# A change to a kernel

A Trainium2 kernel in Tile. Each change is traced through the code before it is run; then its result is given, and at the end why.

## The inputs

From the reference program:

~~~python
D_MODEL = 1024
BATCH = 1
SEQ = 1024
DEPTH = 1
DEC_BATCH = 8
DEC_SEQ = 4
PAST_LEN = 4096
PAGE_SIZE = 128
ATTN_WIDTH = D_MODEL // 2
HEAD_DIM = 64
N_HEADS = ATTN_WIDTH // HEAD_DIM
N_KV_HEADS = 2
GROUP = N_HEADS // N_KV_HEADS
KV_WIDTH = N_KV_HEADS * HEAD_DIM
WINDOW = 128
POOL_WIDTH = D_MODEL - ATTN_WIDTH
POOL_WINDOWS = (2, 4, 8, 16)
N_POOL_GROUPS = len(POOL_WINDOWS)
POOL_GROUP_WIDTH = POOL_WIDTH // N_POOL_GROUPS
POOL_STATE = max(POOL_WINDOWS) - 1
IN_WIDTH = ATTN_WIDTH + 2 * KV_WIDTH + POOL_WIDTH
MIX_WIDTH = ATTN_WIDTH + POOL_WIDTH
D_FF = ((8 * D_MODEL + 3 * 256 - 1) // (3 * 256)) * 256
PLE_DIM = 256
EPS = 1e-6
kernel_name = "hymba_pool_swa_sink_decoder_step"
_drawn_inputs = setup_inputs
def setup_inputs(seed: int = 0) -> dict:
    key = jax.random.key(seed)
    ks = jax.random.split(key, 24)
    f32 = jnp.float32
    def nrm(k, shape, scale):
        return jax.random.normal(k, shape, f32) * scale
    def gain(k, shape):
        return 1.0 + 0.1 * jax.random.normal(k, shape, f32)
    return {
        "x_prompt": nrm(ks[0], (BATCH, SEQ, D_MODEL), 1.0),
        "x_sample": nrm(ks[1], (DEC_BATCH, DEC_SEQ, D_MODEL), 1.0),
        "p_prompt": nrm(ks[2], (DEPTH, BATCH, SEQ, PLE_DIM), 1.0),
        "p_sample": nrm(ks[3], (DEPTH, DEC_BATCH, DEC_SEQ, PLE_DIM), 1.0),
        "cache_k": nrm(ks[4], (DEPTH, DEC_BATCH, WINDOW, N_KV_HEADS, HEAD_DIM), 1.0),
        "cache_v": nrm(ks[5], (DEPTH, DEC_BATCH, WINDOW, N_KV_HEADS, HEAD_DIM), 1.0),
        "state_pool": nrm(ks[6], (DEPTH, DEC_BATCH, POOL_STATE, POOL_WIDTH), 1.0),
        "norm_mix_pre": gain(ks[7], (DEPTH, D_MODEL)),
        "norm_mix_post": gain(ks[8], (DEPTH, D_MODEL)),
        "norm_ffn_pre": gain(ks[9], (DEPTH, D_MODEL)),
        "norm_ffn_post": gain(ks[10], (DEPTH, D_MODEL)),
        "w_in": nrm(ks[11], (DEPTH, D_MODEL, IN_WIDTH), D_MODEL ** -0.5),
        "w_out": nrm(ks[12], (DEPTH, MIX_WIDTH, D_MODEL), MIX_WIDTH ** -0.5),
        "attn_sinks": nrm(ks[13], (DEPTH, N_HEADS), 0.5),
        "w_pool": nrm(ks[14], (DEPTH, N_POOL_GROUPS, POOL_GROUP_WIDTH, POOL_GROUP_WIDTH), POOL_GROUP_WIDTH ** -0.5),
        "pool_scale": gain(ks[15], (DEPTH, POOL_WIDTH)),
        "w_gate": nrm(ks[16], (DEPTH, D_MODEL, D_FF), D_MODEL ** -0.5),
        "w_up": nrm(ks[17], (DEPTH, D_MODEL, D_FF), D_MODEL ** -0.5),
        "w_down": nrm(ks[18], (DEPTH, D_FF, D_MODEL), D_FF ** -0.5),
        "w_ple": nrm(ks[19], (DEPTH, PLE_DIM, D_MODEL), PLE_DIM ** -0.5),
        "w_ple_gate": nrm(ks[20], (DEPTH, D_MODEL, D_MODEL), D_MODEL ** -0.5),
    }
def setup_inputs(seed=0):
    import zlib
    import numpy as np
    out = dict(_drawn_inputs(seed))
    spreads = {}
    factors = {'attn_sinks': 8.0}
    for name, (base, spread) in spreads.items():
        noise = np.random.default_rng([zlib.crc32(name.encode()), seed]).standard_normal(out[name].shape)
        drawn = base * np.exp(spread * noise) if base else spread * noise
        out[name] = __import__('jax').numpy.asarray(drawn.astype(out[name].dtype))
    for name, factor in factors.items():
        out[name] = (out[name] * factor).astype(out[name].dtype)
    return out
~~~

## The kernel

This version passes the check below. Parts that the changes do not touch are left out, as marked.

~~~python
from contextlib import ExitStack
import numpy as np
import concourse.bass as bass
import concourse.tile as tile
from concourse import mybir
from concourse._compat import with_exitstack
from concourse.masks import make_identity
F32 = mybir.dt.float32
F32R = mybir.dt.float32r
AF = mybir.ActivationFunctionType
ALU = mybir.AluOpType
AX = mybir.AxisListType
P = 128
D = 1024
KC = D // P
SEQ = 1024
NDEC, DSEQ = 8, 4
T = SEQ + NDEC * DSEQ
G = 3
N = T // G
NS = (N,) * G
OFF = tuple(N * g for g in range(G + 1))
NX = N
TB = 4
WIN = 128
NB = SEQ // WIN
PW = (2, 4, 8, 16)
PST = 15
FFC = 22
SLAB = 2
NSLAB = FFC // SLAB
AHEAD = 5
LOOK = 4
PLE = 256
EPS = 1e-6
NEG = -1.0e30
UPRE = 16
UEXT = PST + DSEQ
ULEN = UPRE + SEQ + NDEC * UEXT
W_PAIRS = 4
W_RAW = 3
WARM = 8
A_SLOTS = 27
@with_exitstack
def trunk_kernel(
    ctx: ExitStack,
    tc: tile.TileContext,
    x,
    p,
    w_in,
    w_out_a,
    w_out_b,
# ... lines 53 to 60 left out
    sink_d,
    masks,
    dmask,
    pfix,
    ck,
# ... lines 66 to 75 left out
):
    nc = tc.nc
    te, ve, se, ge = nc.tensor, nc.vector, nc.scalar, nc.gpsimd
    cpool = ctx.enter_context(tc.tile_pool(name="cpool", bufs=1))
    wpool = ctx.enter_context(tc.tile_pool(name="wpool", bufs=1))
    apool = ctx.enter_context(tc.tile_pool(name="apool", bufs=1))
    spool = ctx.enter_context(tc.tile_pool(name="spool", bufs=2))
    psum = ctx.enter_context(tc.tile_pool(name="psum", bufs=8, space=bass.MemoryType.PSUM))
    dpool = ctx.enter_context(tc.tile_pool(name="dpool", bufs=1, space=bass.MemoryType.DRAM))
    cnt = [0]
    def nm(s):
        cnt[0] += 1
        return f"{s}{cnt[0]}"
    def act_tile(shape, dt=F32, s="a"):
        return apool.tile(shape, dt, tag="a", bufs=A_SLOTS, name=nm(s))
    def half(g, dt=F32, s="h"):
        return act_tile([P, 4, NS[g]], dt, s)
    pinned = [False]
    def mt(out, src):
        ins = te.transpose(out, src, ident)
        if pinned[0]:
            tc.keep_in_program_order(ins)
    def mm(*args, **kw):
        ins = te.matmul(*args, **kw)
        if pinned[0]:
            tc.keep_in_program_order(ins)
    def bank():
        return psum.tile([P, 512], F32, tag="b", name=nm("b"))
    def tmp(n, s="t", dt=F32):
        return spool.tile([P, n], dt, tag="tmp", bufs=6, name=nm(s), padded_shape=[P, NX])
    def const(shape, src=None, s="c", dt=F32):
        t = cpool.tile(shape, dt, name=nm(s))
        if src is not None:
            nc.scalar.dma_start(t, src)
        return t
    gn = const([P, 4, KC], gains)
    psc, skp, skd = const([P, 4]), const([P, 8]), const([P, 2])
    ident = const([P, P])
    make_identity(nc, ident)
    ones = const([P, P])
    ge.memset(ones, 1.0)
    ones_r = const([P, P], dt=F32R)
    ge.tensor_copy(ones_r, ones)
    epst = const([P, 1])
# ... lines 120 to 122 left out
    def fix(ins):
        if fixed[0]:
            tc.keep_in_program_order(ins)
    def split(hi, lo, src):
        fix(se.copy(hi, src))
        fix(ve.tensor_tensor(lo, src, hi.bitcast(F32), op=ALU.subtract))
    raws, pairs = {}, {}
    def w_load(j):
        if j >= len(plan) or j in raws:
            return
        src, shape = plan[j]
        t = wpool.tile(shape, F32, tag="wr", bufs=W_RAW, name=nm("wr"))
        nc.sync.dma_start(t, src)
        raws[j] = t
    def w_tile(shape, s):
        return wpool.tile(shape, F32R, tag="wp", bufs=2 * W_PAIRS, name=nm(s))
    def w_split(j, home=None):
        if j >= len(plan) or j in pairs:
            return
        w_load(j)
        shape = plan[j][1]
        hi, lo = (home(shape, F32R) if home else w_tile(shape, s) for s in ("wh", "wl"))
        split(hi, lo, raws[j])
        pairs[j] = (hi, lo)
    def weights(j, ahead=W_PAIRS - 1):
        for i in range(j, j + ahead + 1):
            w_split(i)
            w_load(i + 1)
        return pairs[j]
    def add_plan(src, shape):
        plan.append((src, shape))
        return len(plan) - 1
    U0 = [add_plan(w_in[6 + c], [P, KC, P]) for c in range(4)]
    WK = add_plan(w_in[0], [P, KC, P])
    WV = add_plan(w_in[1], [P, KC, P])
    WQ = [add_plan(w_in[2 + c], [P, KC, P]) for c in range(4)]
    WOP = [add_plan(w_out_a[1, j], [P, 4, 256]) for j in range(2)]
    WOA, WO = [], []
    for _ in range(2):
        WOA.append([add_plan(w_out_a[0, j], [P, 4, 256]) for j in range(2)])
        WO.append([None] * 4 + [add_plan(w_out_b[m], [P, KC, P]) for m in range(4)])
    WALK = [(s, (2,)) for s in range(AHEAD)]
    WALK += [(s, (0, 1, 2)) for s in range(AHEAD, NSLAB)]
    WALK += [(s, (0, 1)) for s in range(AHEAD)]
    ITEMS = []
    def item(kind, *js):
        ITEMS.append((kind, js))
        return len(ITEMS) - 1
    def direct_item(src, shape):
        return item("direct", add_plan(src, shape))
    WGU, WD = [], []
    for s, gs in WALK:
        pairs_of = []
        for i in range(SLAB):
# ... lines 177 to 183 left out
            if 0 in gs:
                ju = direct_item(w_gu[c, 1], [P, KC, P])
            js = item("sums", ITEMS[jg][1][0], ITEMS[ju][1][0]) if 0 in gs else None
            pairs_of.append((jg, ju, js))
        WGU.append(pairs_of)
        WD.append(None)
    WPE = [[], []]
    def plan_ple(n, m):
        wp = direct_item(w_ple[m // 4], [P, 2, 512]) if m % 4 == 0 else WPE[n][-1][0]
        WPE[n].append((wp, direct_item(w_pg[m], [P, KC, P])))
    FIRST = 1
    for m in range(FIRST):
# ... lines 196 to 199 left out
    PAIRS = ((1, 0), (3, 2), (5, 4), (7, 6))
    W1 = {a: WPE[0][a] if a == KC - 1 else None for a, _ in PAIRS}
    wp1 = WPE[0][-1][0]
    wp0 = None
    for a in (5, 3, 1):
        if a == 3:
            wp0 = item("home", add_plan(w_ple[0], [P, 2, 512]))
        W1[a] = (wp0 if a < 4 else wp1), direct_item(w_pg[a], [P, KC, P])
    W2 = {}
    for a, b in PAIRS:
        ja = ITEMS[W1[a][1]][1][0] if a == 1 else add_plan(w_pg[a], [P, KC, P])
        jb = add_plan(w_pg[b], [P, KC, P])
        if a == 5:
# ... lines 213 to 215 left out
    def need(k, ahead=LOOK):
        for i in range(len(made), min(k + ahead + 1, len(ITEMS))):
            kind, js = ITEMS[i]
            if kind in ("direct", "home"):
                w_split(js[0], act_tile if kind == "home" else None)
                made[i] = pairs[js[0]]
            elif kind == "half":
# ... lines 223 to 225 left out
                split(*made[i], raws[js[0]][:, 4:8, :])
            else:
                for j in js:
                    w_load(j)
# ... lines 230 to 233 left out
        return made[k]
    def gemm(ps, ops, start=True, stop=True):
        last = len(ops) - 1
        for i, (wh, wl, xh, xl) in enumerate(ops):
            mm(ps, wh, xh, start=start and i == 0, stop=False)
            mm(ps, wh, xl, start=False, stop=False)
            mm(ps, wl, xh, start=False, stop=stop and i == last)
    def ops8(w, xs):
        wh, wl = w
        return [
            (wh[:, k, :], wl[:, k, :], xs[k // 4][0][:, k % 4, :], xs[k // 4][1][:, k % 4, :])
            for k in range(KC)
        ]
    def rstd_steps(acc):
        n = acc.shape[1]
        w = n // TB
        sm = bank()
        for i in range(TB):
            mm(sm[:w, i : i + 1], acc[:, i * w : (i + 1) * w], ones[:, 0:1], start=True, stop=True)
        sd = spool.tile([P, TB], F32, tag="sd", name=nm("sd"))
        se.activation(sd[:w], sm[:w, :TB], AF.Sqrt, bias=epst[:w], scale=1.0 / D)
        ve.reciprocal(sd[:w], sd[:w])
        hl = spool.tile([P, 2, TB], F32R, tag="hl", name=nm("hl"))
        ve.tensor_copy(hl[:w, 0], sd[:w])
        ve.tensor_tensor(hl[:w, 1], sd[:w], hl[:w, 0].bitcast(F32), op=ALU.subtract)
        dgs = []
        for h in range(2):
            dg = tmp(n, "dg", F32R)
            ve.tensor_tensor(
                dg[:w].rearrange("p (i k) -> p i k", k=w),
                ident[:w, :w].unsqueeze(1).to_broadcast([w, TB, w]),
                hl[:w, h].bitcast(F32).unsqueeze(2).to_broadcast([w, TB, w]),
                op=ALU.mult,
            )
            dgs.append(dg)
        yield 6, 14
        ps = bank()
        for h in range(2):
            mm(ps[:, :n], ones_r[:w, :], dgs[h][:w], start=h == 0, stop=h == 1)
        return ps[:, :n]
    def acc_tile(g):
        return spool.tile([P, NS[g]], F32, tag=f"acc{g}", bufs=1, name=nm("acc"))
    def sum_halves(sqs, g):
        a, b = sqs
        ve.tensor_tensor(a, a, b, op=ALU.add)
        ve.tensor_tensor(a[:, 0:2, :], a[:, 0:2, :], a[:, 2:4, :], op=ALU.add)
        acc = acc_tile(g)
        ve.tensor_tensor(acc, a[:, 0, :], a[:, 1, :], op=ALU.add)
        return acc
    def bc4(r):
        return r.unsqueeze(1).to_broadcast([P, 4, r.shape[1]])
    def load(dst, src):
        tc.keep_in_program_order(nc.sync.dma_start(dst, src))
    tc.keep_in_program_order(se.activation(const([P, 1]), epst, AF.Sqrt))
    warm = bank()
    for _ in range(WARM):
        te.matmul(warm[:, :P], ones, ones, start=True, stop=True)
    xr = {}
    def x_load(g, h, n=1):
        xr[g, h] = half(g, s="xr")
        for c in range(0, 4, 4 // n):
            cs = slice(c, c + 4 // n)
            k = slice(4 * h + c, 4 * h + c + 4 // n)
            load(xr[g, h][:, cs, :], x[:, k, OFF[g] : OFF[g + 1]])
    xs, acc1, r1 = [[None] * 2 for _ in range(G)], [None] * G, [None] * G
    def x_operand(g, h):
        t = xr[g, h]
        hi, lo = half(g, F32R), half(g, F32R)
        for c in range(4):
            gc = gn[:, 0, 4 * h + c : 4 * h + c + 1]
            fix(se.activation(hi[:, c, :], t[:, c, :], AF.Identity, scale=gc))
            fix(
                ve.scalar_tensor_tensor(
                    lo[:, c, :], t[:, c, :], gc, hi[:, c, :].bitcast(F32), op0=ALU.mult, op1=ALU.subtract
                )
            )
        xs[g][h] = hi, lo
    def x_squares(g):
        sqs = [xr[g, h] for h in range(2)]
        for t in sqs:
            fix(se.activation(t, t, AF.Square))
        acc1[g] = sum_halves(sqs, g)
    def u_load(c, h):
        j = U0[c]
        if h == 0:
            shape = plan[j][1]
            raws[j] = act_tile(shape) if c == 3 else wpool.tile(shape, F32, tag="wr", bufs=W_RAW, name=nm("wr"))
        load(raws[j][:, 4 * h : 4 * h + 4, :], plan[j][0][:, 4 * h : 4 * h + 4, :])
    def u_split(c, h):
        j = U0[c]
        if h == 0:
            pairs[j] = w_tile(plan[j][1], "wh"), w_tile(plan[j][1], "wl")
        split(*(t[:, 4 * h : 4 * h + 4, :] for t in pairs[j]), raws[j][:, 4 * h : 4 * h + 4, :])
# ... lines 327 to 355 left out
    wpl = wpool.tile([P, 4, P], F32, tag="wr", bufs=W_RAW, name="wpl")
    nc.sync.dma_start(wpl, w_pool)
    mixp, mixa = [None] * G, [None] * G
    def mix_tiles(g):
        return half(g, F32R, "mh"), half(g, F32R, "ml")
# ... lines 361 to 369 left out
    def toks(a, g):
        lo, hi = UPRE + OFF[g], UPRE + min(SEQ, OFF[g + 1])
        parts = [(a[:, lo:hi], slice(0, hi - lo))]
        if hi - lo < NS[g]:
            d = a[:, UPRE + SEQ : ULEN].rearrange("p (b t) -> p b t", t=UEXT)
            parts.append((d[:, :, PST:], slice(hi - lo, NS[g])))
        return parts
    def like(a, v):
        return a.rearrange("p (b t) -> p b t", t=DSEQ) if len(v.shape) == 3 else a
# ... lines 379 to 383 left out
    def u_decode(c):
        return us[c][:, UPRE + SEQ : ULEN].rearrange("p (b t) -> p b t", t=UEXT)
    def u_prod(c, g, h):
        if h == 0:
            ups[c, g] = bank()
        ps = ups[c, g][:, : NS[g]]
        wh, wl = pairs[U0[c]]
        xh, xl = xs[g][h]
        for k in range(4):
            mm(ps, wh[:, 4 * h + k, :], xh[:, k, :], start=h == 0 and k == 0, stop=False)
            mm(ps, wh[:, 4 * h + k, :], xl[:, k, :], start=False, stop=False)
        for k in range(4):
            mm(ps, wl[:, 4 * h + k, :], xh[:, k, :], start=False, stop=h == 1 and k == 3)
    def u_evict(c, g):
        for v, cols in toks(us[c], g):
            ve.tensor_tensor(v, like(ups[c, g][:, cols], v), like(r1[g][:, cols], v), op=ALU.mult)
    def u_norm(steps, g):
        try:
            next(steps)
        except StopIteration as e:
            se.copy(acc1[g], e.value)
            r1[g] = acc1[g]
# ... lines 406 to 429 left out
    for c in range(4):
        u_evict(c, 1)
        se.copy(u_decode(c)[:, :, 0:PST], stt[:, c])
    split(wplh, wpll, wpl)
    norms[2] = rstd_steps(acc1[2])
# ... lines 435 to 444 left out
    def u_pool(c):
        ue, dec = us[c], u_decode(c)
        ge.tensor_copy(ppo[:, c, :], ue[:, UPRE + SEQ - PST : UPRE + SEQ])
        ge.tensor_copy(pso[:, c], dec[:, :, DSEQ:UEXT])
        s = ue
        two = [act_tile([P, ULEN]) for _ in range(min(2, c + 1))]
        for sh in range(c + 1):
            k = 1 << sh
            s2 = two[sh % 2]
            lo = 2 * k - 1
            ge.tensor_tensor(s2[:, lo:ULEN], s[:, lo:ULEN], s[:, lo - k : ULEN - k], op=ALU.add)
            s = s2
        ge.tensor_tensor(s[:, UPRE : UPRE + 16], s[:, UPRE : UPRE + 16], pfx[:, c, :], op=ALU.mult)
        for g in range(G):
            if mixp[g] is None:
                mixp[g] = mix_tiles(g)
            hi, lo = mixp[g]
            for (sv, cols), (uv, _) in zip(toks(s, g), toks(ue, g)):
                ve.scalar_tensor_tensor(sv, sv, 1.0 / PW[c], uv, op0=ALU.mult, op1=ALU.subtract)
                split(like(hi[:, c, cols], sv), like(lo[:, c, cols], sv), sv)
    def u_mix(c):
        for g in range(G):
            ps = bank()
            hi, lo = mixp[g][0][:, c, :], mixp[g][1][:, c, :]
            gemm(ps[:, : NS[g]], [(wplh[:, c, :], wpll[:, c, :], hi, lo)])
            gc = psc[:, c : c + 1]
            se.activation(hi, ps[:, : NS[g]], AF.Identity, scale=gc)
            ve.scalar_tensor_tensor(lo, ps[:, : NS[g]], gc, hi.bitcast(F32), op0=ALU.mult, op1=ALU.subtract)
    qkv = [act_tile([P, T]) for i in range(2)]
    for i, j in enumerate([WK, WV, *WQ]):
        w = weights(j)
        if i < 4:
            qkv.append(act_tile([P, T]))
        dst = qkv[i]
        for g in range(G):
            ps = bank()
            gemm(ps[:, : NS[g]], ops8(w, xs[g]))
            ve.tensor_tensor(dst[:, OFF[g] : OFF[g + 1]], ps[:, : NS[g]], r1[g], op=ALU.mult)
        if i < 4:
            u_pool(i)
        if 1 <= i < 5:
            u_mix(i - 1)
    kT, vT, qT = qkv[0], qkv[1], qkv[2:]
    nc.scalar.dma_start(pp_o, ppo)
    nc.scalar.dma_start(ps_o, pso)
    pinned[0] = False
    misc = act_tile([P, 6, P])
    qd, am, vdec = misc[:, 0, :], misc[:, 1:5, :], misc[: NDEC * DSEQ, 5, :]
    for c in range(4):
        n = NDEC * DSEQ
        ge.tensor_copy(qd[:, c * n : (c + 1) * n], qT[c][:, SEQ:])
    ys = [[half(g, s="y"), None] for g in range(G)]
    nc.scalar.dma_start(am, masks)
    nskp, nskd = const([P, 8]), const([P, 2])
    ge.tensor_scalar(nskp, skp, -1.0, None, op0=ALU.mult)
    ge.tensor_scalar(nskd, skd, -1.0, None, op0=ALU.mult)
    vtok = act_tile([P, NB, P])
    for h in range(2):
        ps = bank()
        for i in range(4):
            b = 4 * h + i
            te.transpose(ps[:, i * P : (i + 1) * P], vT[:, b * P : (b + 1) * P], ident)
        se.copy(vtok[:, 4 * h : 4 * h + 4, :], ps.rearrange("p (b c) -> p b c", c=P))
    ps = bank()
    te.transpose(ps[: NDEC * DSEQ, :P], vT[:, SEQ:], ident)
    se.copy(vdec, ps[: NDEC * DSEQ, :P])
    nc.scalar.dma_start(kp_o, kT[:, SEQ - WIN : SEQ])
    nc.scalar.dma_start(vp_o, vtok[:, NB - 1, :])
    def put(o, lo_tok, n):
        v = o[:, : 4 * n].rearrange("p (c t) -> p c t", t=n)
        at = lo_tok
        while at < lo_tok + n:
            g = max(i for i in range(G) if OFF[i] <= at)
            m = min(lo_tok + n, OFF[g + 1]) - at
            if mixa[g] is None:
                mixa[g] = mix_tiles(g)
            hi, lo = mixa[g]
            src = v[:, :, at - lo_tok : at - lo_tok + m]
            dst = slice(at - OFF[g], at - OFF[g] + m)
            se.copy(hi[:, :, dst], src)
            ve.tensor_tensor(lo[:, :, dst], src, hi[:, :, dst].bitcast(F32), op=ALU.subtract)
            at += m
    def softmax(t, nh, scale, sk, nsk):
        mx = spool.tile([P, nh], F32, tag="mx", name=nm("mx"))
        ve.tensor_reduce(mx, t, axis=AX.X, op=ALU.max)
        nmx = spool.tile([P, nh], F32, tag="nmx", name=nm("nmx"))
        ve.scalar_tensor_tensor(nmx, mx, -scale, nsk, op0=ALU.mult, op1=ALU.min)
        es = spool.tile([P, nh], F32, tag="es", name=nm("es"))
        ve.tensor_tensor(es, sk, nmx, op=ALU.add)
        se.activation(es, es, AF.Exp)
        sm = spool.tile([P, nh], F32, tag="sm", name=nm("sm"))
        for c in range(nh):
            se.activation(
                t[:, c, :], t[:, c, :], AF.Exp, bias=nmx[:, c : c + 1], scale=scale, accum_out=sm[:, c : c + 1]
            )
        ve.tensor_tensor(sm, sm, es, op=ALU.add)
        ve.reciprocal(sm, sm)
        nk = t.shape[2]
        ge.tensor_tensor(t, t, sm.unsqueeze(2).to_broadcast([P, nh, nk]), op=ALU.mult)
    def m4(i):
        return am[:, i, :].unsqueeze(1).to_broadcast([P, 4, WIN])
    def v4(a):
        return a.rearrange("p (c k) -> p c k", k=WIN)
    def scores(b):
        t = act_tile([P, 8, WIN])
        cur = [bank() for _ in range(2)]
        prv = [bank() for _ in range(2)] if b else None
        for c in range(4):
            for which, at in ((cur, b), (prv, b - 1)):
                if which is None:
                    continue
                for kv in range(2):
                    rows = slice(64 * kv, 64 * kv + 64)
                    mm(
                        which[kv][:, c * WIN : (c + 1) * WIN],
                        qT[c][rows, b * WIN : (b + 1) * WIN],
                        kT[rows, at * WIN : (at + 1) * WIN],
                        start=True,
                        stop=True,
                    )
        for kv in range(2):
            tk = t[:, 4 * kv : 4 * kv + 4, :]
            if b:
                se.copy(tk, v4(prv[kv]))
                ve.copy_predicated(tk, m4(0).bitcast(mybir.dt.int32), v4(cur[kv]))
            else:
                ve.tensor_tensor(tk, v4(cur[kv]), m4(1), op=ALU.add)
            hs = slice(4 * kv, 4 * kv + 4)
            softmax(tk, 4, 0.125, skp[:, hs], nskp[:, hs])
        return t
    def turned(b, t):
        ptc = act_tile([P, 8, WIN])
        ptp = act_tile([P, 8, WIN]) if b else None
        for kv in range(2):
            ps = bank()
            hs = slice(4 * kv, 4 * kv + 4)
            for c in range(4):
                mt(ps[:, c * P : (c + 1) * P], t[:, 4 * kv + c, :])
            ve.tensor_tensor(ptc[:, hs, :], v4(ps), m4(2), op=ALU.mult)
            if b:
                ve.tensor_tensor(ptp[:, hs, :], v4(ps), m4(3), op=ALU.mult)
        return [(ptc, b)] + ([(ptp, b - 1)] if b else [])
    def values(b, parts):
        o = bank()
        for n, (pt, at) in enumerate(parts):
            for kv in range(2):
                mm(
                    o[64 * kv : 64 * kv + 64, :],
                    vtok[:, at, 64 * kv : 64 * kv + 64],
                    pt[:, 4 * kv : 4 * kv + 4, :],
                    start=n == 0,
                    stop=n == len(parts) - 1,
                )
        put(o, b * WIN, WIN)
    ckt = act_tile([P, NDEC, WIN])
    cvt = act_tile([P, NDEC, P])
    dmt = act_tile([P, NDEC * WIN + NDEC * DSEQ])
    nc.sync.dma_start(ckt, ck)
    nc.sync.dma_start(cvt, cv)
    nc.sync.dma_start(dmt, dmask)
    NK = NDEC * WIN + NDEC * DSEQ
    def dscores(kv):
        rows = slice(64 * kv, 64 * kv + 64)
        q = qd[rows]
        t = act_tile([P, 1, NK])
        for lo, n in ((0, 512), (512, 512), (1024, NDEC * DSEQ)):
            ps = bank()
            if lo < 1024:
                k = ckt[rows].rearrange("p b w -> p (b w)")[:, lo : lo + n]
            else:
                k = kT[rows, SEQ:]
            mm(ps[:, :n], q, k, start=True, stop=True)
            ve.tensor_tensor(t[:, 0, lo : lo + n], ps[:, :n], dmt[:, lo : lo + n], op=ALU.add)
        softmax(t, 1, 0.125, skd[:, kv : kv + 1], nskd[:, kv : kv + 1])
        return t
    def dturned(t):
        pt = act_tile([P, NDEC + 1, P])
        for lo in (0, 4, 8):
            ps = bank()
            n = min(4, NDEC + 1 - lo)
            if lo < 8:
                for i in range(n):
                    mt(ps[:, i * P : (i + 1) * P], t[:, 0, (lo + i) * P : (lo + i + 1) * P])
                se.copy(pt[:, lo : lo + n, :], ps.rearrange("p (b c) -> p b c", c=P))
            else:
                mt(ps[: NDEC * DSEQ, :P], t[:, 0, 1024:])
                se.copy(pt[: NDEC * DSEQ, 8, :], ps[: NDEC * DSEQ, :P])
        return pt
    def dvalues(kv, pt, o):
        cols = slice(64 * kv, 64 * kv + 64)
        for b in range(NDEC):
            mm(o[cols, :P], cvt[:, b, cols], pt[:, b, :], start=b == 0, stop=False)
        mm(o[cols, :P], vdec[:, cols], pt[: NDEC * DSEQ, 8, :], start=False, stop=True)
    def out_pool(m, g):
        wh, wl = weights(WOP[m // 2], 1)
        cols = slice((m % 2) * P, (m % 2 + 1) * P)
        ps = bank()
        hi, lo = mixp[g]
        gemm(ps[:, : NS[g]], [(wh[:, k, cols], wl[:, k, cols], hi[:, k, :], lo[:, k, :]) for k in range(4)])
        se.copy(ys[g][0][:, m, :], ps[:, : NS[g]])
    acc = [acc_tile(g) for g in range(G)]
    def squares_into(acc_g, src, first):
        if first:
            se.activation(acc_g, src, AF.Square)
        else:
            sq = tmp(src.shape[-1], "sq")
            se.activation(sq, src, AF.Square)
            ve.tensor_tensor(acc_g, acc_g, sq, op=ALU.add)
    def out_attn(m, g):
        wh, wl = weights(WOA[g != 2][m // 2], 1)
        cols = slice((m % 2) * P, (m % 2 + 1) * P)
        ps = bank()
        hi, lo = mixa[g]
        gemm(ps[:, : NS[g]], [(wh[:, k, cols], wl[:, k, cols], hi[:, k, :], lo[:, k, :]) for k in range(4)])
        yv = ys[g][0][:, m, :]
        ve.tensor_tensor(yv, yv, ps[:, : NS[g]], op=ALU.add)
        squares_into(acc[g], yv, m == 0)
        se.activation(yv, yv, AF.Identity, scale=gn[:, 1, m : m + 1])
    def out_proj(m, g):
        w = weights(WO[g != 2][m], 0)
        ps = bank()
        if ys[g][1] is None:
            ys[g][1] = half(g, s="y")
        gemm(ps[:, : NS[g]], ops8(w, [mixa[g], mixp[g]]))
        se.activation(ys[g][1][:, m - 4, :], ps[:, : NS[g]], AF.Identity, scale=gn[:, 1, m : m + 1])
        squares_into(acc[g], ps[:, : NS[g]], False)
    fill = [(out_pool, m, g) for m in range(4) for g in (2, 0, 1)]
    fill += [(out_attn, m, 2) for m in range(4)] + [(out_proj, m, 2) for m in range(4, KC)]
    def filler(n):
        for _ in range(n):
            if fill:
                f, *at = fill.pop(0)
                f(*at)
    order = [5, 6, 7, 0, 1, 2, 3, 4]
    pinned[0] = True
    td = [dscores(kv) for kv in range(2)]
    t = scores(order[0])
    filler(2)
    od = bank()
    pt0 = dturned(td[0])
    filler(1)
    pt1 = dturned(td[1])
    dvalues(0, pt0, od)
    filler(1)
    dvalues(1, pt1, od)
    put(od, SEQ, NDEC * DSEQ)
    kse = act_tile([P, NDEC, WIN])
    ge.tensor_copy(kse[:, :, : WIN - DSEQ], ckt[:, :, DSEQ:])
    ge.tensor_copy(kse[:, :, WIN - DSEQ :], kT[:, SEQ:].rearrange("p (b t) -> p b t", t=DSEQ))
    nc.scalar.dma_start(ks_o, kse)
    nc.scalar.dma_start(vs_o, cvt[DSEQ:, :, :])
    nc.scalar.dma_start(vn_o, vdec)
    for a, b in zip(order, order[1:] + [None]):
        t2 = None if b is None else scores(b)
        filler(1)
        parts = turned(a, t)
        filler(1)
        values(a, parts)
        t = t2
    filler(len(fill))
    x1 = [[None] * 2 for _ in range(G)]
    for g in (2, 0, 1):
# ... lines 707 to 709 left out
    x1d = [[dpool.tile([P, 4, NS[g]], F32, name=nm("x1d")) for _ in range(2)] for g in range(G)]
# ... lines 711 to 714 left out
    def turn(n):
        now[0] += n
        for ch in [ch for ch in chains if ch[2]] or list(chains):
            while ch in chains and ch[1] <= now[0]:
                try:
                    load, wait = next(ch[0])
                except StopIteration:
                    chains.remove(ch)
                    break
                dve[0] = max(dve[0], now[0]) + load / share[0]
                ch[1] = dve[0] + wait
    def chain(steps, wait=0, alone=False):
        chains.append([steps, now[0] + wait, alone])
    def finish(ch_list):
        for ch in ch_list:
            for _ in ch[0]:
                pass
            chains.remove(ch)
    def ffn_steps(g):
        r = yield from rstd_steps(acc[g])
        for yh, xh in zip(ys[g], x1[g]):
            ve.tensor_tensor(yh, yh, bc4(r), op=ALU.mult)
            ve.tensor_tensor(xh, xh, yh, op=ALU.add)
            se.activation(yh, xh, AF.Square)
            yield 20, 0
        yield 0, 13
# ... lines 741 to 743 left out
        for h in range(2):
            nc.sync.dma_start(x1d[g][h], x1[g][h])
            for c in range(4):
                k = 4 * h + c
                ve.scalar_tensor_tensor(
                    ys[g][h][:, c, :], x1[g][h][:, c, :], gn[:, 2, k : k + 1], r, op0=ALU.mult, op1=ALU.mult
                )
            yield 14, 0
# ... lines 752 to 765 left out
    def f_operand(src, g):
        hi, lo = half(g, F32R, "fh"), half(g, F32R, "fl")
        split(hi, lo, src)
        return hi, lo
    f7 = {}
    def t_sum(name):
        (b11, b21), (b12, b22) = ys[0], ys[1]
        out, a, b = {
            "T1": (b11, b12, b11),
            "T3": (b12, b22, b12),
            "T2": (b22, b22, b11),
            "T4": (b21, b21, b22),
        }[name]
        ve.tensor_tensor(out, a, b, op=ALU.subtract)
        f7[name] = f_operand(out, 0)
# ... lines 781 to 801 left out
    def hid_put(g, slot, ht):
        split(new_hid[g][:, slot, :], new_hid[g][:, SLAB + slot, :], ht)
# ... lines 804 to 812 left out
        two = []
# ... lines 814 to 819 left out
    def ops4(w, x):
        return [(w[0][:, k, :], w[1][:, k, :], x[0][:, k, :], x[1][:, k, :]) for k in range(4)]
    def quarter(w, h):
        return tuple(t[:, 4 * h : 4 * h + 4, :] for t in w)
# ... lines 824 to 826 left out
        def product(w, x):
            ps = bank()
            gemm(ps[:, :n], ops4(w, x))
            turn(12)
            return ps[:, :n]
        def direct(w):
            ps = bank()
            gemm(ps[:, :n], ops8(w, fs[2]))
            turn(24)
            return ps[:, :n]
        def add(out, a, ps):
            ve.tensor_tensor(out, a, ps, op=ALU.add)
# ... lines 839 to 873 left out
        ve.tensor_tensor(c21, c21, c11, op=ALU.mult)
# ... lines 875 to 880 left out
        ve.tensor_tensor(u3, u3, p1, op=ALU.mult)
# ... lines 882 to 885 left out
        cols = slice((m % 4) * P, (m % 4 + 1) * P)
        ps = bank()
# ... lines 888 to 903 left out
    def last_down(n, m, g):
        down(n, m, g)
        if m == 0:
            acc3[g] = acc_tile(g)
        squares_into(acc3[g], os_[g][m // 4][:, m % 4, :], m == 0)
    e7 = {}
    def e_sum(name):
        (b11, b21), (b12, b22) = x2[0], x2[1]
        (t1, t3), (t2, t4) = os_[0], os_[1]
        out, a, b = {
            "T1": (t1, b12, b11),
            "T3": (t3, b22, b12),
            "T2": (t2, b22, t1),
            "T4": (t4, b21, t2),
        }[name]
        ve.tensor_tensor(out, a, b, op=ALU.subtract)
        e7[name] = f_operand(out, 0)
# ... lines 921 to 956 left out
    END = len(WALK) - 1
    def downs(n):
        s, gs = WALK[n]
        hid[:] = old_hid
        for half_m in (range(4), range(4, KC)):
            for g in (2, 0, 1):
                for m in half_m:
                    if g in gs:
                        (last_down if g == 2 and s == NSLAB - 1 else down)(n, m, g)
        if s == NSLAB - 1:
            share[0] = 0.1
            chain(ple_steps(2), 19)
# ... lines 969 to 979 left out
        cols = slice((m % 4) * P, (m % 4 + 1) * P)
# ... lines 981 to 988 left out
        ve.tensor_tensor(yo, sg, xm, op=ALU.add)
        nc.sync.dma_start(y_o[:, m, OFF[g] : OFF[g + 1]], yo)
    def ple_out(m, g):
        wp, w = WPE[0][m]
        need(wp)
        pg = bank()
        gemm(pg[:, :N], ops8(need(w), x2s[g]))
        turn(24)
        ple_end(pg[:, :N], wp, m, g)
    def product(w, x):
        ps = bank()
        gemm(ps[:, :N], ops4(w, x))
        turn(12)
        return ps[:, :N]
    p1s = []
    def ple_first(a):
        wp, w = W1[a]
        need(wp)
        wg = need(w)
        if not p1s:
            p1s.append(half(0, s="p1"))
        p1 = p1s[0][:, a // 2, :]
        se.copy(p1, product(quarter(wg, 0), e7["B11"]))
        c11 = tmp(N, "c11")
        ve.tensor_tensor(c11, p1, product(quarter(wg, 1), e7["B21"]), op=ALU.add)
        ple_end(c11, wp, a, 0)
    def ple_rest(a, b):
        wp, w, js = W2[a]
        p1 = p1s[0][:, a // 2, :]
        def add(out, x, ps):
            ve.tensor_tensor(out, x, ps, op=ALU.add)
# ... lines 1020 to 1023 left out
        add(p1, p1, product(s["S2"], e7["T2"]))
        u3 = tmp(N, "u3")
        add(u3, p1, product(s["S3"], e7["T3"]))
        c21 = tmp(N, "c21")
        add(c21, u3, p4)
        ple_end(c21, wp, b, 0)
# ... lines 1030 to 1052 left out
_OUTS = [
    ("y", (P, KC, T)),
    ("kp", (P, WIN)),
    ("vp", (P, P)),
    ("pp", (P, 4, PST)),
    ("ks", (P, NDEC, WIN)),
    ("vs", (WIN - DSEQ, NDEC, P)),
    ("vn", (NDEC * DSEQ, P)),
    ("ps", (P, 4, NDEC, PST)),
]
def _layout(i):
    f = lambda a: np.asarray(a, dtype=np.float32) if not isinstance(a, np.ndarray) else a
    i = {k: f(v) for k, v in i.items()}
    tok = lambda a, s, c: np.concatenate([a.reshape(-1, c), s.reshape(-1, c)]).reshape(T, c // P, P).transpose(2, 1, 0)
    heads = np.concatenate([np.r_[64 * c : 64 * c + 64, 64 * (4 + c) : 64 * (4 + c) + 64] for c in range(4)])
    w_in = i["w_in"][0]
    w_in = w_in[:, np.r_[512:768, heads, 768:1280]]
    w_out = i["w_out"][0][np.r_[heads, 512:1024]]
    tiles = lambda w: w.reshape(w.shape[0] // P, P, w.shape[1] // P, P).transpose(2, 1, 0, 3)
    wd = i["w_down"][0]
    gains = np.stack([i[n][0].reshape(KC, P).T for n in ("norm_mix_pre", "norm_mix_post", "norm_ffn_pre", "norm_ffn_post")], 1)
    sinks = i["attn_sinks"][0]
    q, c = np.arange(WIN)[:, None], np.arange(WIN)[None, :]
    masks = np.stack([1.0 * (c <= q), np.where(c <= q, 0.0, NEG), 1.0 * (q <= c), 1.0 * (q > c)], 1)
    r = np.arange(P)[:, None]
    rb, rj = (r % 32) // DSEQ, r % DSEQ
    kb, kw = np.arange(NDEC * WIN)[None, :] // WIN, np.arange(NDEC * WIN)[None, :] % WIN
    nb, nj = np.arange(NDEC * DSEQ)[None, :] // DSEQ, np.arange(NDEC * DSEQ)[None, :] % DSEQ
    dmask = np.concatenate([(rb == kb) & (kw > rj), (rb == nb) & (nj <= rj)], 1)
    pfix = np.stack([np.maximum(w / (np.arange(16) + 1.0), 1.0) for w in PW])
    out = {
        "x": tok(i["x_prompt"], i["x_sample"], D),
        "p": tok(i["p_prompt"], i["p_sample"], PLE),
        "w_in": tiles(w_in),
        "w_out_a": w_out[:, :512].reshape(2, 4, P, 2, 256).transpose(0, 3, 2, 1, 4),
        "w_out_b": tiles(w_out[:, 512:]),
        "w_pool": i["w_pool"][0].transpose(1, 0, 2),
        "w_gu": np.stack([tiles(i["w_gate"][0]), tiles(i["w_up"][0])], 1),
        "w_dn": wd.reshape(NSLAB, SLAB, P, 2, 512).transpose(0, 3, 2, 1, 4),
        "w_pg": tiles(i["w_ple_gate"][0]),
        "w_ple": i["w_ple"][0].reshape(2, P, 2, 512).transpose(2, 1, 0, 3),
        "gains": gains,
        "pscale": i["pool_scale"][0].reshape(4, P).T,
        "sink_p": np.broadcast_to(sinks, (P, 8)),
        "sink_d": np.repeat(sinks.reshape(2, 4).T, 32, axis=0),
        "masks": masks.astype(np.float32),
        "dmask": np.where(dmask, 0.0, NEG).astype(np.float32),
        "pfix": np.broadcast_to(pfix, (P, 4, 16)).astype(np.float32),
        "ck": i["cache_k"][0].reshape(NDEC, WIN, P).transpose(2, 0, 1),
        "cv": i["cache_v"][0].reshape(NDEC, WIN, P).transpose(1, 0, 2),
        "st": i["state_pool"][0].reshape(NDEC, PST, 4, P).transpose(3, 2, 0, 1),
    }
    return {k: np.ascontiguousarray(v) for k, v in out.items()}
def kernel(**inputs):
    import concourse.bacc as _bacc
    from concourse.bass_utils import run_bass_kernel_spmd as _run
    nc = _bacc.Bacc("TRN2", target_bir_lowering=False, num_devices=1)
    arrays, args = {}, []
    for name, a in _layout(inputs).items():
        arrays[f"in_{name}_dram"] = a
        args.append(nc.dram_tensor(f"in_{name}_dram", a.shape, mybir.dt.from_np(a.dtype), kind="ExternalInput").ap())
    for name, shape in _OUTS:
        args.append(nc.dram_tensor(f"out_{name}_dram", shape, F32, kind="ExternalOutput").ap())
    with tile.TileContext(nc) as tc:
        trunk_kernel(tc, *args)
    r = _run(nc, [arrays], core_ids=[0])
    o = {name: np.asarray(r.results[0][f"out_{name}_dram"]) for name, _ in _OUTS}
    y = o["y"].transpose(2, 1, 0).reshape(T, D)
    kv = lambda a: a.reshape(1, -1, WIN, 2, 64)
    return (
        y[:SEQ].reshape(1, SEQ, D),
        y[SEQ:].reshape(NDEC, DSEQ, D),
        kv(o["kp"].T),
        kv(o["vp"]),
        o["pp"].transpose(2, 1, 0).reshape(1, 1, PST, 512),
        kv(o["ks"].transpose(1, 2, 0)),
        kv(np.concatenate([o["vs"].transpose(1, 0, 2), o["vn"].reshape(NDEC, DSEQ, P)], 1)),
        o["ps"].transpose(2, 3, 1, 0).reshape(1, NDEC, PST, 512),
    )
~~~

## The check

Each version is built for the chip and then run in the instruction-level simulator with its race detector on. The run must end, and the outputs must be finite and agree with the reference within bounds. A version can fail by a data race, a semaphore race, a deadlock, NaN or inf, wrong values, a read of memory that it has not written, or a refusal by the build. The simulator fills memory that was never written with NaN and refuses most reads of bytes that still belong to an earlier tile. Tile gives a tile its slot at its first write; tiles of one tag take their slots in the order in which the code first writes them, while other ready work may be reordered; a deadlock over slots is found when the kernel is built.

## Change 1, to the kernel above

~~~diff
--- before.py
+++ after.py
@@ -21,7 +21,7 @@
 NS = (N,) * G
 OFF = tuple(N * g for g in range(G + 1))
 NX = N
-TB = 4
+TB = 3
 WIN = 128
 NB = SEQ // WIN
 PW = (2, 4, 8, 16)
@@ -40,7 +40,7 @@
 W_PAIRS = 4
 W_RAW = 3
 WARM = 8
-A_SLOTS = 27
+A_SLOTS = 28
 @with_exitstack
 def trunk_kernel(
     ctx: ExitStack,
@@ -246,30 +246,35 @@
         ]
     def rstd_steps(acc):
         n = acc.shape[1]
-        w = n // TB
+        at = (0, P, n - P)
         sm = bank()
-        for i in range(TB):
-            mm(sm[:w, i : i + 1], acc[:, i * w : (i + 1) * w], ones[:, 0:1], start=True, stop=True)
+        for i, lo in enumerate(at):
+            mm(sm[:, i : i + 1], acc[:, lo : lo + P], ones[:, 0:1], start=True, stop=True)
         sd = spool.tile([P, TB], F32, tag="sd", name=nm("sd"))
-        se.activation(sd[:w], sm[:w, :TB], AF.Sqrt, bias=epst[:w], scale=1.0 / D)
-        ve.reciprocal(sd[:w], sd[:w])
+        se.activation(sd, sm[:, :TB], AF.Sqrt, bias=epst, scale=1.0 / D)
+        ve.reciprocal(sd, sd)
         hl = spool.tile([P, 2, TB], F32R, tag="hl", name=nm("hl"))
-        ve.tensor_copy(hl[:w, 0], sd[:w])
-        ve.tensor_tensor(hl[:w, 1], sd[:w], hl[:w, 0].bitcast(F32), op=ALU.subtract)
-        dgs = []
-        for h in range(2):
-            dg = tmp(n, "dg", F32R)
-            ve.tensor_tensor(
-                dg[:w].rearrange("p (i k) -> p i k", k=w),
-                ident[:w, :w].unsqueeze(1).to_broadcast([w, TB, w]),
-                hl[:w, h].bitcast(F32).unsqueeze(2).to_broadcast([w, TB, w]),
-                op=ALU.mult,
-            )
-            dgs.append(dg)
+        ve.tensor_copy(hl[:, 0], sd)
+        ve.tensor_tensor(hl[:, 1], sd, hl[:, 0].bitcast(F32), op=ALU.subtract)
+        dg = spool.tile([P, 2, n], F32R, tag="dg", name=nm("dg"))
+        f = hl.bitcast(F32)
+        rest = n - 2 * P
+        ve.tensor_tensor(
+            dg[:, :, : 2 * P].rearrange("p h (i k) -> p h i k", k=P),
+            ident.unsqueeze(1).unsqueeze(1).to_broadcast([P, 2, 2, P]),
+            f[:, :, 0:2].unsqueeze(3).to_broadcast([P, 2, 2, P]),
+            op=ALU.mult,
+        )
+        ve.tensor_tensor(
+            dg[:, :, 2 * P :],
+            ident[:, P - rest :].unsqueeze(1).to_broadcast([P, 2, rest]),
+            f[:, :, 2:3].to_broadcast([P, 2, rest]),
+            op=ALU.mult,
+        )
         yield 6, 14
         ps = bank()
         for h in range(2):
-            mm(ps[:, :n], ones_r[:w, :], dgs[h][:w], start=h == 0, stop=h == 1)
+            mm(ps[:, :n], ones_r, dg[:, h], start=h == 0, stop=h == 1)
         return ps[:, :n]
     def acc_tile(g):
         return spool.tile([P, NS[g]], F32, tag=f"acc{g}", bufs=1, name=nm("acc"))
@@ -470,6 +475,8 @@
             gc = psc[:, c : c + 1]
             se.activation(hi, ps[:, : NS[g]], AF.Identity, scale=gc)
             ve.scalar_tensor_tensor(lo, ps[:, : NS[g]], gc, hi.bitcast(F32), op0=ALU.mult, op1=ALU.subtract)
+    qm = act_tile([P, NDEC * P + 4 * NDEC * DSEQ], s="qm")
+    ge.memset(qm, 0.0)
     qkv = [act_tile([P, T]) for i in range(2)]
     for i, j in enumerate([WK, WV, *WQ]):
         w = weights(j)
@@ -490,21 +497,29 @@
     pinned[0] = False
     misc = act_tile([P, 6, P])
     qd, am, vdec = misc[:, 0, :], misc[:, 1:5, :], misc[: NDEC * DSEQ, 5, :]
+    QS = P + DSEQ
     for c in range(4):
         n = NDEC * DSEQ
-        ge.tensor_copy(qd[:, c * n : (c + 1) * n], qT[c][:, SEQ:])
+        new = qT[c][:, SEQ:]
+        ge.tensor_copy(qd[:, c * n : (c + 1) * n], new)
+        own = qm[:, c * n : c * n + NDEC * QS].rearrange("p (b s) -> p b s", s=QS)
+        ge.tensor_copy(own[:, :, :DSEQ], new.rearrange("p (b j) -> p b j", j=DSEQ))
     ys = [[half(g, s="y"), None] for g in range(G)]
     nc.scalar.dma_start(am, masks)
     nskp, nskd = const([P, 8]), const([P, 2])
     ge.tensor_scalar(nskp, skp, -1.0, None, op0=ALU.mult)
     ge.tensor_scalar(nskd, skd, -1.0, None, op0=ALU.mult)
-    vtok = act_tile([P, NB, P])
+    vtok, vmix = act_tile([P, NB, P]), act_tile([P, NB, P])
     for h in range(2):
         ps = bank()
         for i in range(4):
             b = 4 * h + i
             te.transpose(ps[:, i * P : (i + 1) * P], vT[:, b * P : (b + 1) * P], ident)
-        se.copy(vtok[:, 4 * h : 4 * h + 4, :], ps.rearrange("p (b c) -> p b c", c=P))
+        four = ps.rearrange("p (b c) -> p b c", c=P)
+        se.copy(vtok[:, 4 * h : 4 * h + 4, :], four)
+        se.copy(vmix[0:64, 4 * h : 4 * h + 4, :], four[0:64])
+        n = 4 - h
+        se.copy(vmix[64:P, 4 * h + 1 : 4 * h + 1 + n, :], four[64:P, :n])
     ps = bank()
     te.transpose(ps[: NDEC * DSEQ, :P], vT[:, SEQ:], ident)
     se.copy(vdec, ps[: NDEC * DSEQ, :P])
@@ -541,100 +556,117 @@
         ve.reciprocal(sm, sm)
         nk = t.shape[2]
         ge.tensor_tensor(t, t, sm.unsqueeze(2).to_broadcast([P, nh, nk]), op=ALU.mult)
-    def m4(i):
-        return am[:, i, :].unsqueeze(1).to_broadcast([P, 4, WIN])
+    def m4(i, n=4):
+        return am[:, i, :].unsqueeze(1).to_broadcast([P, n, WIN])
     def v4(a):
         return a.rearrange("p (c k) -> p c k", k=WIN)
     def scores(b):
         t = act_tile([P, 8, WIN])
-        cur = [bank() for _ in range(2)]
-        prv = [bank() for _ in range(2)] if b else None
+        w = 2 if b else 1
+        first = (b - w + 1) * WIN
+        per = 4 // w
+        both = [[bank() for _ in range(w)] for _ in range(2)]
         for c in range(4):
-            for which, at in ((cur, b), (prv, b - 1)):
-                if which is None:
-                    continue
-                for kv in range(2):
-                    rows = slice(64 * kv, 64 * kv + 64)
-                    mm(
-                        which[kv][:, c * WIN : (c + 1) * WIN],
-                        qT[c][rows, b * WIN : (b + 1) * WIN],
-                        kT[rows, at * WIN : (at + 1) * WIN],
-                        start=True,
-                        stop=True,
-                    )
+            for kv in range(2):
+                rows = slice(64 * kv, 64 * kv + 64)
+                at = (c % per) * w * WIN
+                mm(
+                    both[kv][c // per][:, at : at + w * WIN],
+                    qT[c][rows, b * WIN : (b + 1) * WIN],
+                    kT[rows, first : first + w * WIN],
+                    start=True,
+                    stop=True,
+                )
         for kv in range(2):
             tk = t[:, 4 * kv : 4 * kv + 4, :]
             if b:
-                se.copy(tk, v4(prv[kv]))
-                ve.copy_predicated(tk, m4(0).bitcast(mybir.dt.int32), v4(cur[kv]))
+                for i in range(2):
+                    two = both[kv][i].rearrange("p (c w k) -> p c w k", w=2, k=WIN)
+                    th = tk[:, 2 * i : 2 * i + 2, :]
+                    se.copy(th, two[:, :, 0, :])
+                    ve.copy_predicated(th, m4(0, 2).bitcast(mybir.dt.int32), two[:, :, 1, :])
             else:
-                ve.tensor_tensor(tk, v4(cur[kv]), m4(1), op=ALU.add)
+                ve.tensor_tensor(tk, v4(both[kv][0]), m4(1), op=ALU.add)
             hs = slice(4 * kv, 4 * kv + 4)
             softmax(tk, 4, 0.125, skp[:, hs], nskp[:, hs])
         return t
     def turned(b, t):
-        ptc = act_tile([P, 8, WIN])
-        ptp = act_tile([P, 8, WIN]) if b else None
+        ptx = act_tile([P, 8, WIN])
+        pty = act_tile([P, 8, WIN]) if b else None
         for kv in range(2):
             ps = bank()
             hs = slice(4 * kv, 4 * kv + 4)
             for c in range(4):
                 mt(ps[:, c * P : (c + 1) * P], t[:, 4 * kv + c, :])
-            ve.tensor_tensor(ptc[:, hs, :], v4(ps), m4(2), op=ALU.mult)
             if b:
-                ve.tensor_tensor(ptp[:, hs, :], v4(ps), m4(3), op=ALU.mult)
-        return [(ptc, b)] + ([(ptp, b - 1)] if b else [])
+                ve.tensor_tensor(ptx[:, hs, :], v4(ps), m4(2), op=ALU.mult)
+                ve.tensor_tensor(pty[:, hs, :], v4(ps), m4(3), op=ALU.mult)
+            else:
+                se.copy(ptx[:, hs, :], v4(ps))
+        return ptx, pty
     def values(b, parts):
         o = bank()
-        for n, (pt, at) in enumerate(parts):
+        ptx, pty = parts
+        v = vmix if b else vtok
+        heads = [(slice(64 * kv, 64 * kv + 64), slice(4 * kv, 4 * kv + 4)) for kv in range(2)]
+        for cols, hs in heads:
+            mm(o[cols, :], v[:, b, cols], ptx[:, hs, :], start=True, stop=not b)
+        for i in range(2 if b else 0):
             for kv in range(2):
+                cols, hs = heads[kv]
+                lo = (i + kv) % 2
+                half_of = slice(64 * lo, 64 * lo + 64)
                 mm(
-                    o[64 * kv : 64 * kv + 64, :],
-                    vtok[:, at, 64 * kv : 64 * kv + 64],
-                    pt[:, 4 * kv : 4 * kv + 4, :],
-                    start=n == 0,
-                    stop=n == len(parts) - 1,
+                    v4(o)[cols, :, half_of],
+                    vtok[half_of, b - 1 + lo, cols],
+                    pty[half_of, hs, half_of],
+                    start=False,
+                    stop=i == 1,
                 )
         put(o, b * WIN, WIN)
     ckt = act_tile([P, NDEC, WIN])
     cvt = act_tile([P, NDEC, P])
-    dmt = act_tile([P, NDEC * WIN + NDEC * DSEQ])
+    NK = WIN + NDEC * DSEQ
+    dmt = act_tile([P, 2, NK])
     nc.sync.dma_start(ckt, ck)
     nc.sync.dma_start(cvt, cv)
     nc.sync.dma_start(dmt, dmask)
-    NK = NDEC * WIN + NDEC * DSEQ
-    def dscores(kv):
-        rows = slice(64 * kv, 64 * kv + 64)
-        q = qd[rows]
-        t = act_tile([P, 1, NK])
-        for lo, n in ((0, 512), (512, 512), (1024, NDEC * DSEQ)):
-            ps = bank()
-            if lo < 1024:
-                k = ckt[rows].rearrange("p b w -> p (b w)")[:, lo : lo + n]
-            else:
-                k = kT[rows, SEQ:]
-            mm(ps[:, :n], q, k, start=True, stop=True)
-            ve.tensor_tensor(t[:, 0, lo : lo + n], ps[:, :n], dmt[:, lo : lo + n], op=ALU.add)
-        softmax(t, 1, 0.125, skd[:, kv : kv + 1], nskd[:, kv : kv + 1])
+    def dscores():
+        t = act_tile([P, 2, NK])
+        kvs = [(kv, slice(64 * kv, 64 * kv + 64), bank()) for kv in range(2)]
+        for b in range(NDEC):
+            for _, rows, ps in kvs:
+                mm(ps[:, :WIN], qm[rows, b * P : (b + 1) * P], ckt[rows, b, :], start=b == 0, stop=b == NDEC - 1)
+        for _, rows, ps in kvs:
+            mm(ps[:, WIN:NK], qd[rows], kT[rows, SEQ:], start=True, stop=True)
+        for kv, _, ps in kvs:
+            ve.tensor_tensor(t[:, kv, :], ps[:, :NK], dmt[:, kv, :], op=ALU.add)
+        softmax(t, 2, 0.125, skd, nskd)
         return t
     def dturned(t):
-        pt = act_tile([P, NDEC + 1, P])
-        for lo in (0, 4, 8):
-            ps = bank()
-            n = min(4, NDEC + 1 - lo)
-            if lo < 8:
-                for i in range(n):
-                    mt(ps[:, i * P : (i + 1) * P], t[:, 0, (lo + i) * P : (lo + i + 1) * P])
-                se.copy(pt[:, lo : lo + n, :], ps.rearrange("p (b c) -> p b c", c=P))
-            else:
-                mt(ps[: NDEC * DSEQ, :P], t[:, 0, 1024:])
-                se.copy(pt[: NDEC * DSEQ, 8, :], ps[: NDEC * DSEQ, :P])
+        pt = act_tile([P, 4, P])
+        ps = bank()
+        for kv in range(2):
+            mt(ps[:, kv * P : (kv + 1) * P], t[:, kv, :WIN])
+            mt(ps[: NDEC * DSEQ, (2 + kv) * P : (3 + kv) * P], t[:, kv, WIN:])
+        two = ps.rearrange("p (k r) -> p k r", r=P)
+        se.copy(pt[:, 0:2, :], two[:, 0:2, :])
+        se.copy(pt[: NDEC * DSEQ, 2:4, :], two[: NDEC * DSEQ, 2:4, :])
         return pt
-    def dvalues(kv, pt, o):
-        cols = slice(64 * kv, 64 * kv + 64)
+    def dvalues(pt, o):
+        heads = [slice(64 * kv, 64 * kv + 64) for kv in range(2)]
+        for kv, cols in enumerate(heads):
+            mm(o[cols, :P], vdec[:, cols], pt[: NDEC * DSEQ, 2 + kv, :], start=True, stop=False)
+        by_b = lambda a: a.rearrange("p (c b j) -> p c b j", c=4, j=DSEQ)
         for b in range(NDEC):
-            mm(o[cols, :P], cvt[:, b, cols], pt[:, b, :], start=b == 0, stop=False)
-        mm(o[cols, :P], vdec[:, cols], pt[: NDEC * DSEQ, 8, :], start=False, stop=True)
+            for kv, cols in enumerate(heads):
+                mm(
+                    by_b(o[cols, :P])[:, :, b, :],
+                    cvt[:, b, cols],
+                    by_b(pt[:, kv, :])[:, :, b, :],
+                    start=False,
+                    stop=b == NDEC - 1,
+                )
     def out_pool(m, g):
         wh, wl = weights(WOP[m // 2], 1)
         cols = slice((m % 2) * P, (m % 2 + 1) * P)
@@ -677,16 +709,13 @@
                 f(*at)
     order = [5, 6, 7, 0, 1, 2, 3, 4]
     pinned[0] = True
-    td = [dscores(kv) for kv in range(2)]
+    td = dscores()
     t = scores(order[0])
     filler(2)
+    ptd = dturned(td)
+    filler(1)
     od = bank()
-    pt0 = dturned(td[0])
-    filler(1)
-    pt1 = dturned(td[1])
-    dvalues(0, pt0, od)
-    filler(1)
-    dvalues(1, pt1, od)
+    dvalues(ptd, od)
     put(od, SEQ, NDEC * DSEQ)
     kse = act_tile([P, NDEC, WIN])
     ge.tensor_copy(kse[:, :, : WIN - DSEQ], ckt[:, :, DSEQ:])
@@ -1073,12 +1102,11 @@
     gains = np.stack([i[n][0].reshape(KC, P).T for n in ("norm_mix_pre", "norm_mix_post", "norm_ffn_pre", "norm_ffn_post")], 1)
     sinks = i["attn_sinks"][0]
     q, c = np.arange(WIN)[:, None], np.arange(WIN)[None, :]
-    masks = np.stack([1.0 * (c <= q), np.where(c <= q, 0.0, NEG), 1.0 * (q <= c), 1.0 * (q > c)], 1)
+    masks = np.stack([1.0 * (c <= q), np.where(c <= q, 0.0, NEG), np.where(q < 64, 1.0 * (q <= c), 1.0 * (q > c)), np.where(q < 64, 1.0 * (q > c), 1.0 * (q <= c))], 1)
     r = np.arange(P)[:, None]
     rb, rj = (r % 32) // DSEQ, r % DSEQ
-    kb, kw = np.arange(NDEC * WIN)[None, :] // WIN, np.arange(NDEC * WIN)[None, :] % WIN
     nb, nj = np.arange(NDEC * DSEQ)[None, :] // DSEQ, np.arange(NDEC * DSEQ)[None, :] % DSEQ
-    dmask = np.concatenate([(rb == kb) & (kw > rj), (rb == nb) & (nj <= rj)], 1)
+    dmask = np.concatenate([c > rj, (rb == nb) & (nj <= rj)], 1)[:, None].repeat(2, 1)
     pfix = np.stack([np.maximum(w / (np.arange(16) + 1.0), 1.0) for w in PW])
     out = {
         "x": tok(i["x_prompt"], i["x_sample"], D),
@@ -1106,7 +1134,7 @@
 def kernel(**inputs):
     import concourse.bacc as _bacc
     from concourse.bass_utils import run_bass_kernel_spmd as _run
-    nc = _bacc.Bacc("TRN2", target_bir_lowering=False, num_devices=1)
+    nc = _bacc.Bacc("TRN2", target_bir_lowering=False, num_devices=1, dynamic_dma_scratch_size=1024)
     arrays, args = {}, []
     for name, a in _layout(inputs).items():
         arrays[f"in_{name}_dram"] = a
~~~

### Trace

1. Hunks in order.
- `TB` 4→3; `A_SLOTS` 27→28 (tag "a").
- `rstd_steps`: three 128-token windows, new spool tag "dg" [P,2,352] F32R, full-width `ones_r`.
- New `qm` [P,1152], zeroed on GpSimd, filled with stride `QS`=132.
- New `vmix`, three ScalarE copies per bank.
- `m4(i, n)`; `scores` with N=256 matmuls; `turned` gives `ptx`, `pty`; `values` adds four K=64 matmuls into `o`.
- Decode path: `NK`=160, `dscores` accumulates over 8 batches, `dturned` uses one bank, `dvalues` has strided outputs.
- Host: masks 2 and 3, `dmask`, DMA scratch 1024.

2. `rstd_steps`. n=352, `at`=(0,128,224), `rest`=96. Column 2 of `sm`, partition p, is token 224+p. `ident[:, 32:]` column j selects partition 32+j, token 256+j, which is `dg` column 256+j. Correct. Each `mm` is start and stop at once, so clearing the bits leaves columns 0 and 1 intact. All 128 partitions of `sm`, `sd`, `hl` and `dg` are written; the fill of `epst` is left out.

3. Space. A slot is sized by [P,4,352] fp32 = 5632 B; `qm` at 4608 B fits. Growth is 5632 + 2×2816 ("dg", bufs=2) = 11264 B per partition. If 1024 counts bytes per partition, the scratch drops from 16384 and frees 15360 B, more than the growth. The printed `dma_start` calls sit on sync and scalar queues.

4. `qm`. `own` for c=3 spans 96..96+1056=1152, exactly the tile's end. Batch b, head c, token j lands at 32c+132b+j = 128b + (32c+4b+j), inside block b since 96+28+3=127. So block b holds only batch b's query columns, at the positions `qd` uses, zeros elsewhere from `ge.memset(qm, 0.0)`. Summing eight matmuls gives each row its own batch's scores. The later `mm(ps[:, WIN:NK], ..., start=True)` comes after the group's stop and clears bits only. The kv=0 and kv=1 row tiles have one bank each. `c > rj` equals the old `kw > rj`.

5. `dturned`, `dvalues`. Transposes fill columns 0:256 on all partitions and 256:512 on partitions 0:32; the copies read just those. In `dvalues` the `start=True` matmul covers `o[cols, :P]`, quadrants 0-1 for kv=0 and 2-3 for kv=1, so neither clears the other's bits, and the strided matmuls add onto set bits. Operands start at partition 0 throughout (K=32, then K=128). Closed.

6. `vmix`. Does `se.copy(vmix[64:P, 4*h+1 : 4*h+1+n, :], four[64:P, :n])` stay inside? h=0: n=4, blocks 1..4 from 0..3. h=1: n=3, blocks 5..7 from 4..6. `vmix[64:P, 0]` is never written, and `v = vmix if b else vtok` keeps b=0 off it.

7. `scores`. For b>0: w=2, per=2, `first`=(b-1)·128; c=0,1 go to bank 0 at 0 and 256, c=2,3 to bank 1. `two[:, :, 0]` is the previous block, `two[:, :, 1]` the current. Four banks, separate per kv. For b=0: per=4, at=128c, one bank per kv. Heads map as before.

8. Arithmetic of `values`. In `ps` the partition is key k, the column query q; k<=q is current. `ptx` keeps current for k<64 and previous for k>=64, matching `vmix`. `pty` keeps previous for k<64 (needs q<k, so q<64) and current for k>=64 (q>=64), so its nonzero blocks are the two diagonal 64×64 ones. lo=0 uses `vtok[0:64, b-1]`, lo=1 uses `vtok[64:128, b]`. Right. For b=0 the masked probabilities are exp of about -1e29, zero, so the plain copy suffices.

9. Banks in `values`. All six matmuls write the single bank `o`. The second loop by hand, b=5:
- i=0, kv=0: lo=0, operand rows 0:64, output partitions 0:64, query columns 0:64 of each head.
- i=0, kv=1: lo=1, rows 64:128, partitions 64:128, columns 64:128.
- i=1, kv=0: lo=1, rows 64:128, partitions 0:64, columns 64:128.
- i=1, kv=1: lo=0, rows 0:64, partitions 64:128, columns 0:64.
These are K=64, M=64 tiles at (0,0), (64,64), (64,0), (0,64). The first and third are different row tiles writing the same bank and the same quadrants 0-1; the second and fourth likewise in quadrants 2-3.

10. Does anything keep them apart? The Trainium skill, "TensorE: Matmul & The Clock Gate", states that matmuls start and end in program order but that those in distinct row groups run concurrently, a few ns apart in start. Each of these streams 256 columns, so the third can begin while the first still writes; the second, between them, uses other rows and columns of the array. The third shares its row group with the second and the fourth with the first, which might serialise them in practice, but the Trainium skill does not say that it does. `tc.keep_in_program_order` in `mm` fixes issue order only, and Tile gives two TensorE instructions queue order, no semaphore. No printed line adds a wait.

11. Do disjoint columns help? The Trainium skill, "PSUM — Partial Sum Buffer", says different row tiles cannot access one bank at the same time, that software must synchronise them, and that two such writes into one bank and quadrant raise the collision error at four or more fp32 columns. A different address in the same bank and quadrant still collides. Even the adjacent pair, first and second, are different row tiles in one bank, saved only under the finer quadrant reading. The old `values` had K=128 operands only, and `scores` and `dscores` give each row tile its own bank; this loop does not.

12. Slots. Tag "a" gains `qm` (live from before the qkv loop to `dscores`) and `vmix` (through the last `values`), against one more slot. The decode phase drops two tiles (`td`, `pt` from two each to one). During the qkv loop the count is +1 with +1 slot. In the block loop `vmix` is +1 and `qm` is released. Between `vmix`'s first write and `dscores` it is +2, before the decode phase that formerly used two `td` and two `pt`. No deadlock shows. Left out in part: `need`, `down`, `gate_up`, `ffn_steps`, `ple_steps`; `rstd_steps` still returns [P, n] to its callers.

13. Weighing. Values, coverage and space close in steps 2 to 8. The open item is steps 9 to 11: row tiles 0 and 64 writing bank `o` in the same quadrants with only queue order, first met at `values(5, ...)`, the first block in `order`. A build refusal over the strided PSUM outputs, 4-D operands or the small scratch is possible but unsupported by printed lines. The inner loop over `kv`, with the interleave `lo = (i + kv) % 2`, keeps adjacent matmuls in different quadrants and might satisfy the detector, leaving some room for a pass. The forecast is a PSUM bank conflict reported as a data race.

Verdict before the run: it fails with a data race (chance of passing: 33 in 100).

### Result

The version failed with a data race.

~~~text
PsumBankConflict: PSUM bank conflict (core 0): PE WRITE(b220_1615) and the earlier PE WRITE(b220_1615) both use PSUM bank 7, partitions 0-31, and nothing orders them: the earlier instruction is PE instruction #915 and engine PE is only synchronized with PE instructions through #900. PSUM collision: two Tensor Engine matmuls from different row tiles (stationary operands at SBUF partitions 0 and 64, tiling mode 64x64) write the same PSUM bank quadrant (partitions 0-63 and 0-63) without ordering. The PE array runs different row tiles of one tiling mode concurrently; on trn2 this is NRT error 1004 (PSUM_COLLISION) at 4 or more fp32 columns per matmul and silently wrong sums at 1-2 columns.
Prior Instruction I-1618 :  PE Matmult out=[dt.float32@b220_1615_set:[[512, 64], [128, 4], [1, 64]]] in=[dt.float32@a216_1586_set:[[1024, 64], [128, 4], [1, 64]], dt.float32@a161_1322_set+512:[[1024, 64], [1, 64]]] start_tensor_calc=False stop_tensor_calc=False tile_size=(64, 64) tile_position=(0, 0) 
Current Instruction I-1620 :  PE Matmult out=[dt.float32@b220_1615_set+64:[[512, 64], [128, 4], [1, 64]]] in=[dt.float32@a216_1586_set+65600:[[1024, 64], [128, 4], [1, 64]], dt.float32@a161_1322_set+66176:[[1024, 64], [1, 64]]] start_tensor_calc=False stop_tensor_calc=True tile_size=(64, 64) tile_position=(64, 0) 
~~~

## Trying a fix

Steps 9 to 11 found it: `b220_1615` is `o`; I-1618 at (0, 0) and I-1620 at (64, 0) are its first and third K=64 products, both on partitions 0-63. By step 8's zero blocks of `pty`, K=128 operands give one row tile and the same sums.

~~~diff
--- before.py
+++ after.py
@@ -619,6 +619,6 @@
                 mm(
                     v4(o)[cols, :, half_of],
-                    vtok[half_of, b - 1 + lo, cols],
-                    pty[half_of, hs, half_of],
+                    vtok[:, b - 1 + lo, cols],
+                    pty[:, hs, half_of],
                     start=False,
                     stop=i == 1,
~~~

Every product into `o` now takes all 128 rows, so no two row tiles meet there. The added rows of `pty` are exact zeros by masks 2 and 3, and `vtok` is finite and fully written, so values stay. No tile, bank or slot is added. `scores` and `dscores` keep one row tile per bank. The remaining risk is a second fault after PE instruction #915, in later blocks or the three-window `rstd_steps`. Chance of passing: 88 in 100.

The patched version passed the check.

The run confirms that full-row operands keep the outputs within bounds and clear the conflict; it was not run on a chip. The patch cures the fault, giving up the 64-row operands of the diagonal products but keeping their 64-column split. For "exact zeros by masks 2 and 3": `pty` is multiplied by `m4(3)` alone; mask 2 belongs to `ptx`. No other printed place needs mending.

## Why change 1 failed

The rule is in the message and in the Trainium skill, "PSUM — Partial Sum Buffer": different row tiles may not write one bank quadrant at once, even at disjoint columns. Before the change, `values` used full 128-row operands, one row tile, so queue order was enough.

Each matmul writes 256 fp32 columns, so by both sources an overlap on trn2 gives error 1004; the chip is exposed too.

The trace in hindsight. The forecast was right, by the real cause. Step 9 decided it, and step 13 named the block, `values(5, ...)`.

The message settles step 10's doubt: the matmul in between orders nothing for the checker; on the chip this is not run. It settles step 13's too: the interleave `lo = (i + kv) % 2` is not enough. The build accepted strided PSUM outputs, 4-D operands, scratch and slot count. The patched version's pass supports steps 2 to 8 in the simulator, and its full-row products rest directly on step 8's diagonal blocks.

Step 3 guessed the scratch unit; steps 2 and 12 rested partly on left-out lines.

To carry over. When a change gives matmuls operands of fewer than 128 rows, such as 64-row halves, list each matmul's operand start partition with its output bank and partitions. Two different row tiles of one tiling mode that write the same bank quadrant need a cure, for example a wait or an explicit drain between the writes, separate banks or quadrants, operands that start at the same partition, or full-row operands where the added rows of one operand are exactly zero and those of the other are finite. Disjoint columns and program order are not enough, and the check does not take another matmul issued between them as ordering.
